# A change to a kernel

A Trainium2 kernel in raw Bass. Each change is traced through the code before it is run; then its result is given, and at the end why.

## The inputs

From the reference program:

~~~python
D_MODEL = 1024
BATCH = 1
SEQ = 512
DEPTH = 2
DEC_BATCH = 8
DEC_SEQ = 8
PAST_LEN = 4096
PAGE_SIZE = 128
N_META = 16
RET_HEADS = 4
RET_DK = 256
RET_DV = 512
RET_QK = RET_HEADS * RET_DK
RET_V = RET_HEADS * RET_DV
CHUNK = 128
ROPE_BASE = 10000.0
LRU_WIDTH = 1536
LRU_BLOCKS = 16
LRU_BLOCK = LRU_WIDTH // LRU_BLOCKS
CONV_W = 4
LRU_C = 8.0
EPS = 1e-6
SPLIT_IDX = (RET_QK,
             2 * RET_QK,
             2 * RET_QK + RET_V,
             2 * RET_QK + 2 * RET_V,
             2 * RET_QK + 2 * RET_V + LRU_WIDTH,
             2 * RET_QK + 2 * RET_V + 2 * LRU_WIDTH,
             2 * RET_QK + 2 * RET_V + 2 * LRU_WIDTH + D_MODEL)
IN_COLS = 2 * RET_QK + 2 * RET_V + 2 * LRU_WIDTH + 2 * D_MODEL
kernel_name = "hybrid_retention_rglru_meta_step"
_drawn_inputs = setup_inputs
def setup_inputs(seed: int = 0) -> dict:
    key = jax.random.key(seed)
    ks = jax.random.split(key, 24)
    f32 = jnp.float32
    a0 = jax.random.uniform(ks[12], (DEPTH, LRU_WIDTH), f32, 0.9, 0.999)
    return {
        "x_prompt": jax.random.normal(ks[0], (BATCH, SEQ, D_MODEL), f32),
        "x_sample": jax.random.normal(ks[1], (DEC_BATCH, DEC_SEQ, D_MODEL), f32),
        "state_ret": 0.3 * jax.random.normal(ks[2], (DEPTH, DEC_BATCH, RET_HEADS, RET_DK, RET_DV), f32),
        "state_conv": jax.random.normal(ks[3], (DEPTH, DEC_BATCH, CONV_W - 1, LRU_WIDTH), f32),
        "state_rglru": 0.5 * jax.random.normal(ks[4], (DEPTH, DEC_BATCH, LRU_WIDTH), f32),
        "meta_tokens": jax.random.normal(ks[5], (N_META, D_MODEL), f32),
        "ln_gain": 1.0 + 0.02 * jax.random.normal(ks[6], (DEPTH, D_MODEL), f32),
        "w_in": jax.random.normal(ks[7], (DEPTH, D_MODEL, IN_COLS), f32) * D_MODEL ** -0.5,
        "conv_w": jax.random.normal(ks[8], (DEPTH, CONV_W, LRU_WIDTH), f32) * CONV_W ** -0.5,
        "conv_b": 0.01 * jax.random.normal(ks[9], (DEPTH, LRU_WIDTH), f32),
        "w_r": jax.random.normal(ks[10], (DEPTH, LRU_BLOCKS, LRU_BLOCK, LRU_BLOCK), f32) * LRU_BLOCK ** -0.5,
        "b_r": 0.01 * jax.random.normal(ks[11], (DEPTH, LRU_WIDTH), f32),
        "w_i": jax.random.normal(ks[13], (DEPTH, LRU_BLOCKS, LRU_BLOCK, LRU_BLOCK), f32) * LRU_BLOCK ** -0.5,
        "b_i": 0.01 * jax.random.normal(ks[14], (DEPTH, LRU_WIDTH), f32),
        "lru_lambda": jnp.log(a0) - jnp.log1p(-a0),
        "gn_gain": 1.0 + 0.02 * jax.random.normal(ks[15], (DEPTH, RET_V), f32),
        "w_a": jax.random.normal(ks[16], (DEPTH, RET_V, D_MODEL), f32) * RET_V ** -0.5,
        "w_b": jax.random.normal(ks[17], (DEPTH, LRU_WIDTH, D_MODEL), f32) * LRU_WIDTH ** -0.5,
        "w_o": jax.random.normal(ks[18], (DEPTH, D_MODEL, D_MODEL), f32) * D_MODEL ** -0.5,
        "final_gain": 1.0 + 0.02 * jax.random.normal(ks[19], (D_MODEL,), f32),
    }
def setup_inputs(seed=0):
    import zlib
    import numpy as np
    out = dict(_drawn_inputs(seed))
    spreads = {}
    factors = {'b_r': 23.056, 'b_i': 8.0, 'gn_gain': 6.314, 'final_gain': 8.029}
    for name, (base, spread) in spreads.items():
        noise = np.random.default_rng([zlib.crc32(name.encode()), seed]).standard_normal(out[name].shape)
        drawn = base * np.exp(spread * noise) if base else spread * noise
        out[name] = __import__('jax').numpy.asarray(drawn.astype(out[name].dtype))
    for name, factor in factors.items():
        out[name] = (out[name] * factor).astype(out[name].dtype)
    return out
~~~

## The kernel

This version passes the check below. Parts that the changes do not touch are left out, as marked.

~~~python
import concourse.bass as bass
from concourse import mybir
from contextlib import ExitStack
import numpy as np
D_MODEL, DEPTH, SEQ, N_META = 1024, 2, 512, 16
DEC_BATCH, DEC_SEQ, PAST_LEN = 8, 8, 4096
HEADS, DK, DV = 4, 256, 512
LRU, LRU_BLOCK, CONV_W, LRU_C = 1536, 96, 4, 8.0
EPS, ROPE_BASE = 1e-6, 10000.0
P = 128
TP = N_META + SEQ
TS = DEC_BATCH * DEC_SEQ
T = TP + TS
HALF = T // 2
HALVES = ((0, HALF), (HALF, T))
KT = D_MODEL // P
LT = LRU // P
GROUPS = 4
TB = 5
TAIL = T - 4 * P
TAILP = TP - 4 * P
BLK = [P, P, P, P, TAIL]
RING = 4
AHEAD = 3
S_RING = 4
PAIRS = ((0, 0), (0, 1), (1, 0), (1, 1), (1, 2), (2, 1), (2, 2))
GATE_ROWS = (((0, 0, 96),), ((0, 96, 128), (1, 0, 64)), ((1, 64, 128), (2, 0, 32)), ((2, 0, 128),))
# ... lines 28 to 35 stand in the diff
PAIRED = 2
GROWS = 6
ORDER = (0, 2, 4, 6, 1, 3, 5, 7)
RAW = 4
# ... lines 40 to 47 stand in the diff
C_D4 = 2 * T
# ... lines 49 to 55 stand in the diff
L_CB = L_CW + LT * CONV_W
L_BR = L_CB + LT
L_BI = L_BR + LT
L_LAM = L_BI + LT
L_CST = L_LAM + LT
L_H0 = L_CST + LT * DEC_BATCH * 3
L_W = L_H0 + LT * DEC_BATCH
SEQS = 1 + DEC_BATCH
def constants():
# ... lines 65 to 72 left out
    log_g = np.log1p(-(2.0 ** (-5.0 - np.arange(HEADS))))
# ... lines 74 to 77 left out
    for h in range(HEADS):
        x = np.arange(TP)[None, :] - p[:, None]
        decay[h] = np.where(x >= 0, np.exp(log_g[h] * np.maximum(x, 0)), 0) * scale
        d = r[None, :] - r[:, None]
        ok = (d >= 0) & (seq[None, :] == seq[:, None])
        c[:TAIL, C_D4 + h * TAIL:C_D4 + (h + 1) * TAIL] = np.where(ok, np.exp(log_g[h] * np.maximum(d, 0)), 0) * scale
        for j in range(4):
            c[:, C_KD + h * TB + j] = np.exp(log_g[h] * (TP - 1 - P * j - p)) * scale
# ... lines 86 to 91 stand in the diff
    return c, decay
class Phase:
    def __init__(self, before, passes, units, jobs):
# ... lines 95 to 108 left out
        self.after = (self.job0 + passes * len(ring), self.unit0 + passes * units, self.full0 + passes * full)
# ... lines 110 to 139 left out
    at = (0, 0, 0)
# ... lines 141 to 143 left out
        at = out[name].after
# ... lines 145 to 147 left out
def trunk(nc, x_in, w_units, gate_w, packs, final_gain, consts, decay, state_ret,
# ... lines 149 to 151 left out
    MUL, ADD, SUB = ALU.mult, ALU.add, ALU.subtract
    ds = bass.ds
    ctx = ExitStack()
    with ctx:
# ... lines 156 to 160 left out
        def alias(name, of_offset, shape, dt=f32):
            return nc.alloc_sbuf_tensor_at(name, shape, dt, offset=of_offset)
# ... lines 163 to 168 left out
        cst = keep("cst", [P, C_W])
# ... lines 170 to 184 left out
        region = (top[0] + 31) // 32 * 32
        def place(plan, start):
            at, out = start, {}
            for name, shape, dt in plan:
                at = (at + 31) // 32 * 32
                out[name] = (at, nc.alloc_sbuf_tensor_at(name, shape, dt, offset=at))
                at += int(np.prod(shape[1:])) * 4
            assert at <= nc.sbuf_usable_end, (at, nc.sbuf_usable_end)
            return out
        R = place([("qk", [P, 4, T], f32), ("qk_hi", [P, 4, T], f32r), ("vo", [P, TB * 512], f32),
                   ("vtok_lo", [P, TB, DV], f32r), ("vtok_hi", [P, TB, DV], f32r),
# ... lines 196 to 201 stand in the diff
                              "sc", "sc_hi", "zz", "qz", "S"))
        qk_lo = alias("qk_lo", R["qk"][0], [P, 4, T], f32r)
        ktok_lo = alias("ktok_lo", R["ktok"][0], [P, TB, DK], f32r)
        sc_lo = alias("sc_lo", R["sc"][0], [P, SC_W], f32r)
        oa = alias("oa", R["qk"][0], [P, 4, T])
# ... lines 207 to 213 stand in the diff
                    ("xc", [P, 3, T], f32), ("zl", [P, 3, T], f32), ("rr", [P, 3, T], f32),
# ... lines 215 to 224 stand in the diff
        sg_at = (nc.sbuf_usable_end - KT * T * 4) // 32 * 32
        assert sg_at >= Lr["gw"][0] and sg_at >= Mr["xT"][0] + KT * T * 4
        sg = alias("sg", sg_at, [P, KT, T])
        Nr = place([("sq", [P, 2, T], f32), ("sqs", [P, KT // 2, T], f32)], region)
        sq, sqs = (Nr[n][1] for n in ("sq", "sqs"))
        assert region + (2 + KT // 2) * T * 4 <= R["vo"][0]
# ... lines 231 to 245 left out
        pair = [ctx.enter_context(nc.psum_tensor(f"bank{i}", [P, 2 * 512], f32)) for i in range(RING // 2)]
        pair += [ctx.enter_context(nc.psum_tensor(n, [P, 2 * 512], f32)) for n in ("sums", "last")]
        bank = [pair[i // 2][:, i % 2 * 512:i % 2 * 512 + 512] for i in range(RING)]
        sums = [pair[2][:, 0:512], pair[2][:, 512:1024]]
        v_last, o_last = pair[3][:, 0:512], pair[3][:, 512:1024]
        grown = sums + [v_last, o_last]
        kt_bank = [sums[0], sums[1], sums[0]]
        def sem(name):
            return ctx.enter_context(nc.semaphore(name))
        unit_in = [sem(f"unit_in{i}") for i in range(RING)]
        unit_hi, unit_lo, unit_done = sem("unit_hi"), sem("unit_lo"), sem("unit_done")
        psum_full = sem("psum_full")
        bank_free = [sem(f"bank_free{i}") for i in range(RING)]
        const_in, trig_in, ones_ready, x_ready, x_stored, x_again = (sem(n) for n in (
            "const_in", "trig_in", "ones_ready", "x_ready", "x_stored", "x_again"))
        gain_in = sem("gain_in")
        xgh_ready, xg_ready = sem("xgh_ready"), sem("xg_ready")
        x_init = [sem(f"x_init{i}") for i in range(KT // 2)]
        sq_ready, sqs_ready, sum_ready, std_ready, xnf_ready, xnh_ready, xn_ready = (sem(n) for n in (
            "sq_ready", "sqs_ready", "sum_ready", "std_ready", "xnf_ready", "xnh_ready", "xn_ready"))
        lam_ready, lamexp_ready, par_ready = sem("lam_ready"), sem("lamexp_ready"), sem("par_ready")
        oapl_ready = sem("oapl_ready")
        qz_clear = sem("qz_clear")
        lp_in, dec_in, qk_ready = sem("lp_in"), sem("dec_in"), sem("qk_ready")
        qkh_ready, qkl_ready, kt_full, kt_free, kt_ready, kth_ready = (sem(n) for n in (
            "qkh_ready", "qkl_ready", "kt_full", "kt_free", "kt_ready", "kth_ready"))
        vth_ready, scm_ready, sch_ready, zero_ready, rest_ready, scr_in, st_in = (sem(n) for n in (
            "vth_ready", "scm_ready", "sch_ready", "zero_ready", "rest_ready", "scr_in", "st_in"))
        v_tail_full, v_tail_ready = sem("v_tail_full"), sem("v_tail_ready")
        zt_ready, ktok_ready, vtok_ready, sc_ready = (sem(n) for n in (
            "zt_ready", "ktok_ready", "vtok_ready", "sc_ready"))
        oraw_ready, o_last_full, var_ready, rsd_ready, on_ready = (sem(n) for n in (
            "oraw_ready", "o_last_full", "var_ready", "rsd_ready", "on_ready"))
# ... lines 279 to 284 stand in the diff
        gwh_ready, gwl_ready, xch_ready, xcl_ready = (sem(n) for n in (
            "gwh_ready", "gwl_ready", "xch_ready", "xcl_ready"))
        gw_free, gw_in = sem("gw_free"), [sem("gw_in0"), sem("gw_in1")]
        xb_ready, xc_ready, zlt_ready, i_ready, at_ready, sqrt_ready, ob_ready = (sem(n) for n in (
            "xb_ready", "xc_ready", "zlt_ready", "i_ready", "at_ready", "sqrt_ready", "ob_ready"))
        gate_free, mix_in = sem("gate_free"), [sem("mix_in0"), sem("mix_in1")]
        lru_left = sem("lru_left")
        lru_out, obh_ready, obl_ready = sem("lru_out"), sem("obh_ready"), sem("obl_ready")
        ga_ready, ga_used, gb_ready = sem("ga_ready"), sem("ga_used"), sem("gb_ready")
        mg_ready, mgh_ready, mgl_ready = sem("mg_ready"), sem("mgh_ready"), sem("mgl_ready")
        y_ready, y_stored, passed = sem("y_ready"), sem("y_stored"), sem("passed")
        def wait_job(eng, ph, l, it, name):
            p = PH[ph]
            if p.ends[name]:
                eng.wait_ge(unit_done, l * UNITS_LAYER + it * p.units + (p.unit0 + p.nth[name]))
            else:
                eng.wait_ge(psum_full, l * FULL_LAYER + it * p.full + (p.full0 + p.nth[name]))
        def apart(eng):
            eng.sem_inc(passed, 1)
        def psum_of(ph, name):
            return bank[PH[ph].index[name] % RING]
        def freed(ph, name):
            return bank_free[PH[ph].index[name] % RING]
        def wait_bank(eng, ph, l, it, name):
            p = PH[ph]
            n = p.index[name]
            eng.wait_ge(bank_free[n % RING], l * (JOBS_LAYER // RING) + it * (p.count // RING)
                        + ((p.job0 + n) // RING + 1))
        GROUP = [2] + [4] * DEPTH
# ... lines 314 to 326 left out
        def split_hi(act, ph, l, it, i):
# ... lines 328 to 332 left out
            act.activation(w_hi[:, n % RING, :], w_raw[:, n % RING, :], ACT.Copy).then_inc(unit_hi, 1)
        def split_lo(dve, ph, l, it, i):
# ... lines 335 to 339 left out
            dve.tensor_tensor(w_lo[:, n % RING, :], w_raw[:, n % RING, :], w_hi[:, n % RING, :].bitcast(f32),
                              SUB).then_inc(unit_lo, 1)
# ... lines 342 to 412 left out
        def _(pool):
# ... lines 414 to 423 left out
            for l in range(0, DEPTH):
# ... lines 425 to 431 left out
                for h in range(0, HEADS):
# ... lines 433 to 435 left out
                    def load_state(n):
                        s, b = n % S_RING, ORDER[n]
                        src = state_ret[ds(l, 1), b, ds(h, 1), :].rearrange("l h (c p) e -> p (l h c) e", c=2)
                        pool.dma_start(S[:, s, :, :], src).then_inc(s_in[s], 16)
                    def store_state(n):
                        s, b = n % S_RING, ORDER[n]
                        dst = ret_s[ds(l, 1), b, ds(h, 1), :].rearrange("l h (c p) e -> p (l h c) e", c=2)
                        pool.dma_start(dst, S[:, s, :, :]).then_inc(s_out[s], 16)
# ... lines 444 to 448 left out
                    for pair in range(S_RING // PAIRED):
                        pool.wait_ge(s_upd, hh * (DEC_BATCH // PAIRED) + (pair + 1))
# ... lines 451 to 453 left out
                        for n in range(pair * PAIRED, pair * PAIRED + PAIRED):
                            pool.wait_ge(s_out[n], (hh * uses(n) + 1) * 16)
                            apart(pool)
                            load_state(n + S_RING)
                    power(slice(0, 4), P, hh * 2 + 1)
                    power(slice(4, 5), P, hh * 2 + 2)
                    for k in range(3):
                        what = (slice(None),) + PIECES[k]
                        pool.wait_ge(oah_ready, hh * len(PIECES) + (k + 1))
# ... lines 463 to 469 stand in the diff
                    for pair in range(S_RING // PAIRED, DEC_BATCH // PAIRED):
                        pool.wait_ge(s_upd, hh * (DEC_BATCH // PAIRED) + (pair + 1))
# ... lines 472 to 474 left out
                    for s in range(S_RING):
# ... lines 476 to 478 left out
                def load_gates(g):
# ... lines 480 to 482 left out
                    dst = gw[:, g % 2, :, :].rearrange("p a (q c) -> p a q c", q=4)
                    for to, q, r0, r1, c0, c1 in GATE_RECTS:
# ... lines 485 to 491 stand in the diff
                    pool.wait_ge(gw_free, l * 6 + g + 2)
                    for tiles_done, parts in ((2, ((0, 0, 96, 128), (0, 1, 0, 96), (1, 1, 64, 128))), (3, ((1, 2, 0, 64),))):
# ... lines 494 to 509 left out
                pool.wait_ge(ob_ready, l * LT + LT)
# ... lines 511 to 525 left out
            pool.wait_ge(dec_in, 16 * (DEPTH * HEADS + 1))
            pool.wait_ge(x_stored, 16 * (DEPTH - 1))
        @block.scalar
        def _(act):
# ... lines 530 to 548 left out
            def first_hi(i):
                act.wait_ge(unit_in[i], 16)
                act.activation(w_hi[:, i, :], w_raw[:, i, :], ACT.Copy).then_inc(unit_hi, 1)
# ... lines 552 to 569 left out
            for l in range(0, DEPTH):
                root(l)
                def norm_hi(k):
                    act.wait_ge(xnf_ready, l * KT + (k + 1))
                    act.activation(xn_hi[:, k, :], xnf[:, k % 2, :], ACT.Copy).then_inc(xnh_ready, 1)
                if l == 0:
                    first_hi(2)
                for h in range(0, HEADS):
# ... lines 578 to 585 left out
                    for i in range(11):
                        if i == 4:
                            act.wait_ge(qk_ready, hh * 2 + 2)
                            act.activation(qk_hi[:, 2:4, :], qk[:, 2:4, :], ACT.Copy).then_inc(qkh_ready, 1)
                        if i >= 8:
                            tanh_z(i)
                        if i == 7:
                            act.wait_ge(v_tail_full, hh + 1)
                            act.activation(vtok_hi[0:TAIL, 4, :], v_last[0:TAIL, :], ACT.Copy).then_inc(vth_ready, 1)
                        split_hi(act, "R", l, h, i)
                        if h == 0:
                            for k in NORM_AT.get(i, ()):
# ... lines 598 to 604 stand in the diff
                            act.activation(ktok_hi[0:TAIL, 4, :], ktok[0:TAIL, 4, :], ACT.Copy)
                            act.drain().then_inc(kth_ready, 1)
# ... lines 607 to 616 left out
                    for j in range(4):
                        name = ("inner", j)
                        wait_job(act, "R", l, h, name)
                        act.activation(o_tok[:, j, :], psum_of("R", name)[:, :], ACT.Copy)\
# ... lines 621 to 633 stand in the diff
                        act.wait_ge(oa_ready, hh * len(PIECES) + (k + 1))
                        what = (slice(None),) + piece
                        act.activation(oa_hi[what], oa[what], ACT.Copy).then_inc(oah_ready, 1)
# ... lines 637 to 639 left out
                act.wait_ge(ret_stored, l * HEADS + (HEADS + 1))
# ... lines 641 to 644 left out
                def xb(it, g, t):
# ... lines 646 to 652 left out
                    for n, (a, b) in enumerate(HALVES):
                        name = (("proj", g, t), n)
                        wait_job(act, "L", l, it, name)
                        ps = psum_of("L", name)
                        if n == 0:
                            act.activation(xpad[:, t, 3:3 + HALF], ps[:, 0:HALF], ACT.Copy)\
                               .then_inc(freed("L", name), 1)
                        else:
                            act.activation(xpad[:, t, 3 + HALF:3 + TP], ps[:, 0:TP - HALF], ACT.Copy)
                            act.activation(xpad[:, t, TP + 3:].rearrange("p (b x) -> p b x", b=DEC_BATCH)[:, :, 3:],
                                           ps[:, TP - HALF:HALF].rearrange("p (b x) -> p b x", b=DEC_BATCH),
                                           ACT.Copy).then_inc(freed("L", name), 1)
# ... lines 665 to 670 left out
                def high_xc(gg, t):
                    act.wait_ge(xc_ready, gg * 3 + (t + 2))
                    apart(act)
                    act.activation(xc_hi[:, t, :], xc[:, t, :], ACT.Copy).then_inc(xch_ready, 1)
# ... lines 675 to 807 left out
        def _(dve):
# ... lines 809 to 818 left out
            def add_square(n, k, cols=slice(0, T), count=None):
                if k % GROUP[n]:
                    part = sqs[:, k // GROUP[n], cols]
# ... lines 822 to 842 left out
            for l in range(0, DEPTH):
# ... lines 844 to 855 left out
                def norm(k):
# ... lines 857 to 861 left out
                    if k >= 1:
                        dve.wait_ge(xnh_ready, l * KT + k)
                        dve.tensor_tensor(xn_lo[:, k - 1, :], xnf[:, (k - 1) % 2, :],
                                          xn_hi[:, k - 1, :].bitcast(f32), SUB).then_inc(xn_ready, 1)
                for h in range(0, HEADS):
                    hh = l * HEADS + h
                    def grow(pair, c):
                        dve.wait_ge(grown_full, hh * GROWS + (pair * 2 + c + 1))
                        for i in range(PAIRED):
                            s = (pair * PAIRED + i) % S_RING
                            dve.wait_ge(s_in[s], (hh * (DEC_BATCH // S_RING) + 1) * 16)
                            dve.scalar_tensor_tensor(S[:, s, c, :], S[:, s, c, :], cst[:, ds(h + C_G8, 1)],
                                                     grown[i][:, :], MUL, ADD).then_inc(grown_free, 1)
                        if c == 1:
                            dve.drain().then_inc(s_upd, 1)
                    def grow_four(c):
                        dve.wait_ge(grown_full, hh * GROWS + (4 + c + 1))
                        for s in range(S_RING):
                            dve.wait_ge(s_in[s], (hh * (DEC_BATCH // S_RING) + 2) * 16)
                            dve.scalar_tensor_tensor(S[:, s, c, :], S[:, s, c, :], cst[:, ds(h + C_G8, 1)],
                                                     grown[s][:, :], MUL, ADD).then_inc(grown_free, 1)
                            if c == 1 and s % PAIRED:
                                dve.drain().then_inc(s_upd, 1)
                    def silu(i, which=(0, 1)):
                        for n in which:
# ... lines 887 to 890 left out
                            dve.scalar_tensor_tensor(zz[:, i - 8, a:b], zz[:, i - 8, a:b], 1.0,
                                                     psum_of("R", name)[:, 0:HALF], ADD, MUL)\
                               .then_inc(freed("R", name), 1)
                    dve.drain()
                    cos_now, sin_now = (trig[:, 0, :], trig[:, 1, :]) if h == 0 else (cos, sin)
                    for i in range(11):
                        turn = rot_k if h == 0 and i == 3 else rot
                        if i < 4:
                            at = i // 2 * 2
                            for n, (a, b) in enumerate(HALVES):
                                name = (("proj", i), n)
                                wait_job(dve, "R", l, h, name)
                                ps = psum_of("R", name)[:, 0:HALF]
                                if i % 2 == 0:
                                    dve.tensor_tensor(qk[:, at, a:b], ps, cos_now[:, a:b], MUL)
                                    dve.tensor_tensor(qk[:, at + 1, a:b], ps, sin_now[:, a:b], MUL)\
                                       .then_inc(freed("R", name), 1)
                                else:
                                    dve.tensor_tensor(turn[:, 0, a:b], ps, sin_now[:, a:b], MUL)
                                    dve.tensor_tensor(turn[:, 1, a:b], ps, cos_now[:, a:b], MUL)\
                                       .then_inc(freed("R", name), 1)
# ... lines 912 to 916 left out
                            if i == 1:
                                dve.wait_ge(const_in, 32)
                                dve.wait_ge(qz_clear, l + 1)
                                for c in range(2):
                                    for g in range(2):
                                        at = g * (QUAD + DEC_SEQ) + 16
                                        dve.tensor_tensor(
                                            qz[:, c, :].rearrange("p (j r) -> p j r", j=4)[:, :, at:at + DEC_SEQ],
                                            qk[:, c, TP:T].rearrange("p (j r) -> p j r", j=4)
# ... lines 926 to 931 stand in the diff
                                dve.wait_ge(ret_stored, hh + 1)
                        elif i == 9:
# ... lines 934 to 949 left out
                        if i == 7:
                            dve.wait_ge(vth_ready, hh * TB + 1)
                            dve.tensor_tensor(vtok_lo[0:TAIL, 4, :], v_last[0:TAIL, :],
                                              vtok_hi[0:TAIL, 4, :].bitcast(f32), SUB).then_inc(v_tail_ready, 1)
                        if i != 9:
                            split_lo(dve, "R", l, h, i)
                        if h == 0:
                            for k in {1: (0, 1), 2: (2,), 3: (3, 4), 4: (5, 6), 5: (7, 8)}.get(i, ()):
# ... lines 958 to 963 stand in the diff
                            dve.tensor_tensor(qk_lo[:, 2:4, :], qk[:, 2:4, :], qk_hi[:, 2:4, :].bitcast(f32), SUB)
                            dve.drain().then_inc(qkl_ready, 1)
                            dve.wait_ge(kth_ready, hh + 1)
                            dve.tensor_tensor(ktok_lo[:, 0:4, :], ktok[:, 0:4, :], ktok_hi[:, 0:4, :].bitcast(f32), SUB)
                            dve.tensor_tensor(ktok_lo[0:TAIL, 4, :], ktok[0:TAIL, 4, :],
                                              ktok_hi[0:TAIL, 4, :].bitcast(f32), SUB)
                            dve.drain().then_inc(ktok_ready, 1)
                        if i == 7:
                            for n, j in enumerate(VALUE_ORDER[1:]):
                                dve.wait_ge(vth_ready, hh * TB + (n + 2))
                                dve.tensor_tensor(vtok_lo[:, j, :], v_bank(j)[:, :], vtok_hi[:, j, :].bitcast(f32),
                                                  SUB).then_inc(freed("R", ("v", j)), 1)
# ... lines 976 to 984 stand in the diff
                                name = ("score", n)
                                wait_job(dve, "R", l, h, name)
                                j, a, b, _ = SCORE_JOBS[n][0]
                                made = dve.tensor_tensor(sc[:, SC_OFF[j] + a:SC_OFF[j] + b],
# ... lines 989 to 995 stand in the diff
                                last.rearrange("p (j r) -> p j r", j=4)[:, :, 16:32],
                                ps[0:TAIL, TAILP:TAIL].rearrange("p (j r) -> p j r", j=4),
                                cst[0:TAIL, ds(h * TAIL + (C_D4 + TAILP), TS)].rearrange("p (j r) -> p j r", j=4),
                                MUL).then_inc(freed("R", name), 1)
# ... lines 1000 to 1008 left out
                    def variance(j, last):
                        rows = P
                        dve.wait_ge(oraw_ready, hh * TB + (j + 1))
# ... lines 1012 to 1022 left out
                    def low_oa(k):
                        what = (slice(None),) + PIECES[k]
                        dve.wait_ge(oah_ready, hh * len(PIECES) + (k + 1))
                        dve.tensor_tensor(oa_lo[what], oa[what], oa_hi[what].bitcast(f32), SUB).then_inc(oal_ready, 1)
                    def gate(c, a, b, ps):
                        return dve.scalar_tensor_tensor(oa[:, c, a:b], ps, gn_half[:, ds(h * 4 + c, 1)], zz[:, c, a:b],
                                                        MUL, MUL)
                    for j in range(4):
                        variance(j, j == 3)
                    dve.wait_ge(rsd_ready, hh * 2 + 1)
# ... lines 1033 to 1038 stand in the diff
                        gate(c, 0, 4 * P, psum_of("R", ("oT", c))[:, :]).then_inc(freed("R", ("oT", c)), 1)
                        dve.drain().then_inc(oa_ready, 1)
                        if c == 0:
                            dve.wait_ge(rsd_ready, hh * 2 + 2)
                            normalize(4).then_inc(on_ready, 1)
                    ps, last = psum_of("R", ("oT", 3)), psum_of("R", ("oT", 4))
# ... lines 1045 to 1049 left out
                    gate(3, 0, HALF, ps[:, 0:HALF]).then_inc(freed("R", ("oT", 3)), 1)
# ... lines 1051 to 1061 left out
                    dve.tensor_scalar(samples(oa[:, 3, TP:T]), transposed(3), gain, None, MUL)\
                       .then_inc(freed("R", ("oT", 4)), 1)
# ... lines 1064 to 1074 left out
                    for m in range(KT):
                        for n, (a, b) in enumerate(HALVES):
                            name = (("wa", m), n)
                            wait_job(dve, "R", l, h, name)
                            if h == 0:
                                dve.tensor_copy(acc[:, m, a:b], psum_of("R", name)[:, 0:HALF])\
                                   .then_inc(freed("R", name), 1)
                            else:
                                dve.tensor_tensor(acc[:, m, a:b], psum_of("R", name)[:, 0:HALF], acc[:, m, a:b], ADD)\
                                   .then_inc(freed("R", name), 1)
# ... lines 1085 to 1089 left out
                dve.wait_ge(ret_stored, l * HEADS + (HEADS + 1))
# ... lines 1091 to 1184 left out
                for it in range(0, 2):
                    for g in range(2):
                        gg = l * GROUPS + it * 2 + g
                        last = None if (it, g) == (0, 0) else (it - 1 + g, 1 - g)
# ... lines 1189 to 1311 left out
        def _(pe):
# ... lines 1313 to 1323 left out
            def project(ph, l, it, tile, i, which=(0, 1), left=None):
                x_hi, x_lo = left or (xn_hi, xn_lo)
                wait_unit(ph, l, it, i)
                for n in which:
# ... lines 1328 to 1330 left out
                    ps = psum_of(ph, name)[:, 0:HALF]
# ... lines 1332 to 1334 left out
            def project_first(ph, l, it, ready, first=0, left=None, sums_at=None, behind=3):
                x_hi, x_lo = left or (xn_hi, xn_lo)
# ... lines 1337 to 1354 left out
            def square_sums(n, which=(0, 1)):
                parts = KT // GROUP[n]
                for i in which:
                    a, b = HALVES[i]
                    for part in range(parts):
                        if part < parts - 1 or n < DEPTH:
                            pe.wait_ge(sqs_ready, added(n, (part + 1) * GROUP[n] - 1))
# ... lines 1362 to 1366 left out
            def three_of(ps, left_hi, left_lo, right_hi, right_lo, first, last):
                pe.matmul(ps, left_hi, right_hi, start=first, stop=False)
                pe.matmul(ps, left_lo, right_hi, start=False, stop=False)
                return pe.matmul(ps, left_hi, right_lo, start=False, stop=last)
            pe.wait_ge(ones_ready, 1)
            for l in range(0, DEPTH):
                for h in range(0, HEADS):
                    hh = l * HEADS + h
                    def cross(part):
                        for c in range(2):
                            for n in range(part * S_RING, part * S_RING + S_RING):
                                s, b = n % S_RING, ORDER[n]
                                at = b // 2 * QUAD
# ... lines 1380 to 1388 stand in the diff
                        for i in range(PAIRED):
                            ins = growth(i, ORDER[pair * PAIRED + i], c)
                        ins.then_inc(grown_full, 1)
                    def growth(i, b, c):
                        rows = slice(b % 4 * ROWS, b % 4 * ROWS + 3 * DEC_SEQ)
                        return pe.matmul(grown[i][:, :], kst[rows, b // 4, c * P:c * P + P], vst[rows, b // 4, :],
                                         start=True, stop=True)
                    def grow_four(c):
                        pe.wait_ge(grown_free, hh * (2 * DEC_BATCH) + (DEC_BATCH + c * S_RING + 1))
# ... lines 1398 to 1407 left out
                    def values(u):
                        wait_unit("R", l, h, 4 + u)
                        for j in VALUE_ORDER:
# ... lines 1411 to 1413 left out
                            elif u == 0:
                                pe.wait_ge(grown_free, hh * (2 * DEC_BATCH) + 1)
# ... lines 1416 to 1457 left out
                    for n, parts in enumerate(SCORE_JOBS):
                        name = ("score", n)
                        wait_bank(pe, "R", l, h, name)
                        for j, a, b, to in parts:
                            rows = BLK[j]
                            for c in range(2):
                                left, queries = slice(j * P, j * P + rows), slice(j * P + a, j * P + b)
# ... lines 1465 to 1472 left out
                    for i in range(4):
                        name = ("inner", i)
                        wait_bank(pe, "R", l, h, name)
                        for j in range(i + 1):
                            at = slice(SC_OFF[j] + (i - j) * P, SC_OFF[j] + (i - j) * P + P)
                            ins = three_of(psum_of("R", name)[:, :], sc_hi[:, at], sc_lo[:, at],
                                           vtok_hi[:, j, :], vtok_lo[:, j, :], j == 0, j == i)
# ... lines 1480 to 1508 stand in the diff
                        wait_bank(pe, "R", l, h, name)
                        for j in range(4):
                            ins = pe.transpose(psum_of("R", name)[:, j * P:j * P + P],
                                               o_tok[:, j, c * P:c * P + P], ident)
# ... lines 1513 to 1536 left out
                        if m % 4 == 0:
                            grow_four(m // 4)
                pe.wait_ge(grown_free, (l + 1) * (HEADS * 2 * DEC_BATCH) + 1)
# ... lines 1540 to 1546 stand in the diff
                        if which < 3:
                            if which == 0 and gg >= 1:
                                pe.wait_ge(gate_free, 6 * gg - 1 + gate)
                            elif which:
                                pe.wait_ge(gate_free, 6 * gg + 2 * (which - 1) + 1 + gate)
                        for n, (a, b) in enumerate(HALVES):
                            if which == 3:
                                name = (("gate", g, 3, gate), n)
                                wait_bank(pe, "L", l, it, name)
                                ps = psum_of("L", name)[:, 0:HALF]
                            else:
                                name = ("apart", g, which, gate, n)
                                ps = pair[2 + gate][:, n * 512:n * 512 + HALF]
# ... lines 1560 to 1582 left out
                for m in range(KT):
# ... lines 1584 to 1586 left out
                    for n, (a, b) in enumerate(HALVES):
                        name = (("wb", m), n)
                        wait_bank(pe, "B", l, 0, name)
                        for k in range(LT):
                            if m == 0 and n == 0:
                                pe.wait_ge(obl_ready, l * LT + (k + 1))
# ... lines 1593 to 1612 left out
    return np.concatenate(parts, axis=1)
# ... lines 1614 to 1658 left out
    for at, name in ((L_CB, "conv_b"), (L_BR, "b_r"), (L_BI, "b_i"), (L_LAM, "lru_lambda")):
# ... lines 1660 to 1662 left out
    ins = {
        "x": x.T.reshape(KT, P, T).transpose(1, 0, 2).reshape(P, KT * T),
        "w_units": weight_stream(a["w_in"], a["w_a"], a["w_b"], a["w_o"]),
        "gate_w": gate_blocks(a["w_r"], a["w_i"]),
        "packs": packs,
        "final_gain": tiles(a["final_gain"]),
# ... lines 1669 to 1693 left out
~~~

## The check

Each version is built for the chip and then run in the instruction-level simulator with its race detector on. The run must end, and the outputs must be finite and agree with the reference within bounds. A version can fail by a data race, a semaphore race, a deadlock, NaN or inf, wrong values, a read of memory that it has not written, or a refusal by the build. The simulator fills memory that was never written with NaN and refuses most reads of bytes that still belong to an earlier tile.

## Change 1, to the kernel above

~~~diff
--- before.py
+++ after.py
@@ -28,8 +28,8 @@
 GATE_RECTS = ((1, 0, 96, 128, 96, 128), (1, 2, 96, 128, 0, 64), (1, 1, 0, 64, 96, 128), (1, 3, 0, 64, 0, 64),
               (2, 3, 64, 128, 64, 128), (2, 5, 64, 128, 0, 32), (2, 4, 0, 32, 64, 128), (2, 6, 0, 32, 0, 32),
               (0, 0, 0, 128, 0, 128), (3, 6, 0, 128, 0, 128))
-SCORE_JOBS = (((0, 0, 264, 0),), ((0, 264, 528, 0),), ((1, 0, 400, 0),), ((2, 0, 272, 0),),
-              ((3, 0, 144, 0), (4, 0, TAIL, 144)))
+SCORE_JOBS = (((0, 0, 256, 0),), ((0, 256, 512, 0),), ((1, 0, 384, 0),), ((2, 0, 256, 0),),
+              ((3, 0, 128, 0), (4, 0, TAIL, 128)))
 KEY_BLOCKS = ((0, 1), (2, 3), (4,))
 STACK = 4
 QUAD = 32
@@ -40,8 +40,8 @@
 VALUE_ORDER = (4, 0, 1, 2, 3)
 PIECES = ((0, slice(0, 4 * P)), (1, slice(0, 4 * P)), (2, slice(0, 4 * P)), (3, slice(0, HALF)),
           (slice(0, 3), slice(4 * P, T)), (3, slice(HALF, T)))
-SC_OFF = (0, 592, 1056, 1392, 1600)
-SC_W = 1600 + P
+SC_OFF = (0, 512, 896, 1152, 1280)
+SC_W = 1280 + P
 ROWS = 32
 XPAD = TP + 3 + DEC_BATCH * (DEC_SEQ + 3)
 C_COS, C_SIN = 0, T
@@ -49,7 +49,8 @@
 C_KD = C_D4 + HEADS * TAIL
 C_GQ = C_KD + HEADS * TB
 C_G8 = C_GQ + HEADS * DEC_SEQ
-C_ID = C_G8 + HEADS
+C_QT = C_G8 + HEADS
+C_ID = C_QT + HEADS * TAILP
 C_W = C_ID + P
 L_LN, L_GN = 0, KT
 L_CW = L_GN + HEADS * 4
@@ -86,6 +87,7 @@
         c[:TAILP, C_KD + h * TB + 4] = np.exp(log_g[h] * (TAILP - 1 - r[:TAILP])) * scale
         c[TAILP:TAIL, C_KD + h * TB + 4] = np.exp(log_g[h] * (DEC_SEQ - 1 - (r[TAILP:] - TAILP) % DEC_SEQ)) * scale
         c[:, C_GQ + h * DEC_SEQ:C_GQ + (h + 1) * DEC_SEQ] = np.exp(log_g[h] * (np.arange(DEC_SEQ) + 1))
+        c[:, C_QT + h * TAILP:C_QT + (h + 1) * TAILP] = np.exp(log_g[h] * (np.arange(TAILP) - (TAILP - 1)))
         c[:, C_G8 + h] = np.exp(log_g[h] * DEC_SEQ)
     c[:, C_ID:C_ID + P] = np.eye(P)
     decay[HEADS] = decay[0]
@@ -196,6 +198,8 @@
                    ("ktok", [P, TB, DK], f32), ("ktok_hi", [P, TB, DK], f32r),
                    ("kst", [P, 2, DK], f32r), ("vst", [P, 2, DV], f32r), ("kst3", [P, DK], f32r),
                    ("sc", [P, SC_W], f32), ("sc_hi", [P, SC_W], f32r),
+                   ("behind", [P, 6 * DV - 2 * SC_W], f32), ("qt", [P, 2, TAILP], f32), ("qt_hi", [P, 2, TAILP], f32r),
+                   ("qt_lo", [P, 2, TAILP], f32r),
                    ("zz", [P, 4, T], f32), ("qz", [P, 2, DEC_BATCH * QUAD], f32), ("S", [P, S_RING, 2, DV], f32)], region)
         qk, qk_hi, vo, vtok_lo, vtok_hi, ktok, ktok_hi, kst, vst, kst3, sc, sc_hi, zz, qz, S = (
             R[n][1] for n in ("qk", "qk_hi", "vo", "vtok_lo", "vtok_hi", "ktok", "ktok_hi", "kst", "vst", "kst3",
@@ -207,7 +211,9 @@
         oa_lo = alias("oa_lo", R["qk"][0], [P, 4, T], f32r)
         oa_hi = alias("oa_hi", R["qk_hi"][0], [P, 4, T], f32r)
         rot = alias("rot", R["zz"][0], [P, 2, T])
-        Sp = alias("Sp", R["sc"][0], [P, 2, DV])
+        S_hi, S_lo = alias("S_hi", R["sc"][0], [P, 2, DV], f32r), alias("S_lo", R["sc"][0] + 2 * DV * 4, [P, 2, DV], f32r)
+        Sp = alias("Sp", R["sc"][0] + 4 * DV * 4, [P, 2, DV])
+        qt, qt_hi, qt_lo = R["qt"][1], R["qt_hi"][1], R["qt_lo"][1]
         vst3 = alias("vst3", R["vo"][0] + 4 * DV * 4, [P, DV], f32r)
         o_tok = vo[:, :].rearrange("p (j e) -> p j e", j=TB)
         Lr = place([("ob", [P, LT, T], f32), ("xpad", [P, 3, XPAD], f32), ("ct", [P, 624], f32),
@@ -215,10 +221,11 @@
                     ("ii", [P, 3, T], f32), ("aa", [P, 3, T], f32),
                     ("gw", [P, 2, 2, 4 * P], f32), ("gw_hi", [P, 2, 4 * P], f32r), ("gw_lo", [P, 2, 4 * P], f32r),
                     ("xc_hi", [P, 3, T], f32r), ("xc_lo", [P, 3, T], f32r),
-                    ("mix_hi", [P, 2, T], f32r)], region)
+                    ("mix_hi", [P, T], f32r)], region)
         ob, xpad, ct, xc, zl, rr, ii, aa, gw, gw_hi, gw_lo, xc_hi, xc_lo, mix_hi = (Lr[n][1] for n in (
             "ob", "xpad", "ct", "xc", "zl", "rr", "ii", "aa", "gw", "gw_hi", "gw_lo", "xc_hi", "xc_lo", "mix_hi"))
-        mix_lo = alias("mix_lo", Lr["ob"][0] + (LT - 3) * T * 4, [P, 2, T], f32r)
+        mix_hi = [mix_hi, alias("mix_hi1", Lr["ob"][0] + (LT - 1) * T * 4, [P, T], f32r)]
+        mix_lo = [alias(f"mix_lo{i}", Lr["ob"][0] + (LT - 3 + i) * T * 4, [P, T], f32r) for i in range(2)]
         ob_lo = alias("ob_lo", Lr["ob"][0], [P, LT, T], f32r)
         Mr = place([("ob_hi", [P, LT, T], f32r), ("xT", [P, KT, T], f32)], Lr["xpad"][0])
         ob_hi, xT = Mr["ob_hi"][1], Mr["xT"][1]
@@ -279,6 +286,7 @@
         s_in = [sem(f"s_in{i}") for i in range(S_RING)]
         s_out = [sem(f"s_out{i}") for i in range(S_RING)]
         s_upd, sp_ready, sp_out = sem("s_upd"), sem("sp_ready"), sem("sp_out")
+        spx_hi, spx_lo, tail_full, tail_ready = sem("spx_hi"), sem("spx_lo"), sem("tail_full"), sem("tail_ready")
         grown_full, grown_free = sem("grown_full"), sem("grown_free")
         oa_ready, oah_ready, oal_ready, r_done, ret_stored = (sem(n) for n in (
             "oa_ready", "oah_ready", "oal_ready", "r_done", "ret_stored"))
@@ -463,7 +471,7 @@
                         apart(pool)
                         pool.tensor_tensor(oa_lo[what], oa[what], oa_hi[what].bitcast(f32), SUB).then_inc(oapl_ready, 1)
                     pool.dma_start(dec[:, :], decay[ds(h + 1, 1)].rearrange("o p w -> (o p) w")).then_inc(dec_in, 16)
-                    pool.wait_ge(sp_ready, hh * 2 + 2)
+                    pool.wait_ge(sp_ready, hh + 1)
                     apart(pool)
                     dst = ret_p[ds(l, 1), ds(h, 1), :].rearrange("l h (c p) e -> p (l h c) e", c=2)
                     pool.dma_start(dst, Sp[:, :, :]).then_inc(sp_out, 16)
@@ -485,7 +493,7 @@
                         pool.dma_start(dst[r0:r1, :, to, c0:c1], src[r0:r1, :, q, c0:c1]).then_inc(gw_in[g % 2], 16)
                 def mix(g, to, tile, r0, r1, which):
                     left, right = (mix_hi, xc_hi) if which == 0 else (mix_lo, xc_lo)
-                    pool.dma_start(left[r0:r1, to, :].bitcast(f32), right[r0:r1, tile, :].bitcast(f32))\
+                    pool.dma_start(left[to][r0:r1, :].bitcast(f32), right[r0:r1, tile, :].bitcast(f32))\
                         .then_inc(mix_in[to], 16)
                 def mixes(g):
                     gg = l * GROUPS + g
@@ -598,7 +606,9 @@
                                 norm_hi(k)
                         if i == 2:
                             act.wait_ge(qk_ready, hh * 2 + 1)
-                            act.activation(qk_hi[:, 0:2, :], qk[:, 0:2, :], ACT.Copy).then_inc(qkh_ready, 1)
+                            act.activation(qt_hi[:, :, :], qt[:, :, :], ACT.Copy)
+                            act.activation(qk_hi[:, 0:2, :], qk[:, 0:2, :], ACT.Copy)
+                            act.drain().then_inc(qkh_ready, 1)
                         if i == 5:
                             act.wait_ge(kt_ready, hh + 1)
                             act.activation(ktok_hi[:, 0:4, :], ktok[:, 0:4, :], ACT.Copy)
@@ -621,13 +631,13 @@
                            .then_inc(freed("R", name), 1)
                         act.drain().then_inc(oraw_ready, 1)
                     for c in range(2):
-                        name = ("state", c)
-                        wait_job(act, "R", l, h, name)
-                        act.activation(Sp[:, c, :], psum_of("R", name)[:, :], ACT.Copy).then_inc(freed("R", name), 1)
-                        act.drain().then_inc(sp_ready, 1)
-                        if c == 0:
-                            act.wait_ge(o_last_full, hh + 1)
-                            act.activation(o_tok[:, 4, :], o_last[:, :], ACT.Copy).then_inc(oraw_ready, 1)
+                        act.wait_ge(tail_full, hh + 1)
+                        act.activation(Sp[:, c, :], sums[c][:, :], ACT.Copy).then_inc(tail_ready, 1)
+                    for c in range(2):
+                        wait_job(act, "R", l, h, ("state", c))
+                        act.activation(S_hi[:, c, :], psum_of("R", ("state", c))[:, :], ACT.Copy).then_inc(spx_hi, 1)
+                    act.wait_ge(o_last_full, hh + 1)
+                    act.activation(o_tok[:, 4, :], o_last[:, :], ACT.Copy).then_inc(oraw_ready, 1)
                     for k, piece in enumerate(PIECES):
                         if k in (3, 5):
                             tanh_z(11, (k // 5,))
@@ -926,6 +936,9 @@
                                             [:, :, g * DEC_SEQ:g * DEC_SEQ + DEC_SEQ],
                                             cst[:, ds(h * DEC_SEQ + C_GQ, DEC_SEQ)].rearrange("p (o t) -> p o t", o=1)
                                             .to_broadcast([P, 4, DEC_SEQ]), MUL)
+                                dve.tensor_tensor(qt[:, :, :], qk[:, 0:2, 4 * P:TP],
+                                                  cst[:, h * TAILP + C_QT:(h + 1) * TAILP + C_QT]
+                                                  .rearrange("p (o t) -> p o t", o=1).to_broadcast([P, 2, TAILP]), MUL)
                             if i % 2:
                                 dve.drain().then_inc(qk_ready, 1)
                             if i == 3:
@@ -958,6 +971,7 @@
                                 norm(k)
                         if i == 2:
                             dve.wait_ge(qkh_ready, hh * 2 + 1)
+                            dve.tensor_tensor(qt_lo[:, :, :], qt[:, :, :], qt_hi[:, :, :].bitcast(f32), SUB)
                             dve.tensor_tensor(qk_lo[:, 0:2, :], qk[:, 0:2, :], qk_hi[:, 0:2, :].bitcast(f32), SUB)
                         if i == 5:
                             dve.wait_ge(qkh_ready, hh * 2 + 2)
@@ -976,9 +990,7 @@
                             dve.drain().then_inc(vtok_ready, 1)
                         if i == 9:
                             grow(1, 0)
-                            for j in range(3):
-                                dve.memset(sc[:, SC_OFF[j + 1] - TS:SC_OFF[j + 1]], 0.0)
-                            dve.memset(sc[:, SC_OFF[4] - TS:SC_W], 0.0)
+                            dve.memset(sc[:, SC_OFF[4]:SC_W], 0.0)
                             dve.drain()
                             dve.wait_ge(dec_in, hh * 16 + 16)
                             for n in range(len(SCORE_JOBS)):
@@ -989,7 +1001,7 @@
                                                          psum_of("R", name)[:, 0:b - a], dec[:, a:b], MUL)
                                 if n < len(SCORE_JOBS) - 1:
                                     made.then_inc(freed("R", name), 1)
-                            last, ps = sc[0:TAIL, SC_OFF[4]:SC_W], psum_of("R", name)[:, 144:144 + TAIL]
+                            last, ps = sc[0:TAIL, SC_OFF[4]:SC_W], psum_of("R", name)[:, P:P + TAIL]
                             dve.tensor_tensor(last[:, 0:TAILP], ps[0:TAIL, 0:TAILP],
                                               cst[0:TAIL, ds(h * TAIL + C_D4, TAILP)], MUL)
                             dve.tensor_tensor(
@@ -1033,6 +1045,15 @@
                     for j in range(4):
                         normalize(j)
                     dve.drain().then_inc(on_ready, 1)
+                    for c in range(2):
+                        dve.wait_ge(spx_hi, hh * 2 + c + 1)
+                        dve.tensor_tensor(S_lo[:, c, :], psum_of("R", ("state", c))[:, :], S_hi[:, c, :].bitcast(f32),
+                                          SUB).then_inc(spx_lo, 1)
+                    for c in range(2):
+                        dve.wait_ge(tail_ready, hh * 2 + c + 1)
+                        dve.tensor_tensor(Sp[:, c, :], psum_of("R", ("state", c))[:, :], Sp[:, c, :], ADD)\
+                           .then_inc(freed("R", ("state", c)), 1)
+                    dve.drain().then_inc(sp_ready, 1)
                     variance(4, True)
                     for c in range(3):
                         wait_job(dve, "R", l, h, ("oT", c))
@@ -1380,9 +1401,7 @@
                                 if c == 0:
                                     pe.wait_ge(s_in[s], (hh * (DEC_BATCH // S_RING) + (n // S_RING + 1)) * 16)
                                 ins = pe.matmul(o_last[at:at + QUAD, :], qz[:, c, b * QUAD:b * QUAD + QUAD],
-                                                S[:, s, c, :], start=(n < 4 and c == 0), stop=(n >= 4 and c == 1))
-                        if part == DEC_BATCH // S_RING - 1:
-                            ins.then_inc(o_last_full, 1)
+                                                S[:, s, c, :], start=(n < 4 and c == 0), stop=(n >= 4 and c == 1 and at > 0))
                     def grow(pair, c):
                         n = pair * 2 + c
                         pe.wait_ge(grown_free, hh * (2 * DEC_BATCH) + (n * PAIRED + 1))
@@ -1480,29 +1499,29 @@
                         done("R", name, ins)
                     pe.wait_ge(ktok_ready, hh + 1)
                     pe.wait_ge(rest_ready, hh + 1)
-                    def prompt_tail(c):
-                        wait_bank(pe, "R", l, h, ("state", c))
-                        pe.matmul(psum_of("R", ("state", c))[:, :], kst3[:, c * P:c * P + P], vst3[:, :],
-                                  start=True, stop=False)
                     def prompt_state(c):
                         name = ("state", c)
                         cols = slice(c * P, c * P + P)
+                        wait_bank(pe, "R", l, h, name)
                         for j in range(4):
                             ins = three_of(psum_of("R", name)[:, :], ktok_hi[:, j, cols], ktok_lo[:, j, cols],
-                                           vtok_hi[:, j, :], vtok_lo[:, j, :], False, j == 3)
+                                           vtok_hi[:, j, :], vtok_lo[:, j, :], j == 0, j == 3)
                         done("R", name, ins)
                     at = slice(SC_OFF[4], SC_W)
                     three_of(o_last[:, :], sc_hi[0:TAIL, at], sc_lo[0:TAIL, at],
                              vtok_hi[0:TAIL, 4, :], vtok_lo[0:TAIL, 4, :], False, False)
-                    for j in range(4):
-                        at = slice(SC_OFF[j] + (4 - j) * P, SC_OFF[j] + (4 - j) * P + TAIL)
-                        three_of(o_last[0:TAIL, :], sc_hi[:, at], sc_lo[:, at],
-                                 vtok_hi[:, j, :], vtok_lo[:, j, :], False, False)
-                    prompt_tail(0)
-                    prompt_tail(1)
+                    pe.wait_ge(grown_free, hh * (2 * DEC_BATCH) + DEC_BATCH + 1)
+                    for c in range(2):
+                        ins = pe.matmul(sums[c][:, :], kst3[:, c * P:c * P + P], vst3[:, :], start=True, stop=True)
+                    ins.then_inc(tail_full, 1)
                     prompt_state(0)
+                    prompt_state(1)
                     cross(1)
-                    prompt_state(1)
+                    for c in range(2):
+                        pe.wait_ge(spx_lo, hh * 2 + c + 1)
+                        ins = three_of(o_last[0:TAILP, :], qt_hi[:, c, :], qt_lo[:, c, :], S_hi[:, c, :], S_lo[:, c, :],
+                                       False, c == 1)
+                    ins.then_inc(o_last_full, 1)
                     pe.wait_ge(on_ready, hh * 2 + 1)
                     for c in range(4):
                         name = ("oT", c)
@@ -1540,7 +1559,7 @@
                 apart(pe)
                 def gates(it, g, which):
                     gg = l * GROUPS + it * 2 + g
-                    x_hi, x_lo = [(xc_hi[:, 0], xc_lo[:, 0]), (mix_hi[:, 0], mix_lo[:, 0]), (mix_hi[:, 1], mix_lo[:, 1]),
+                    x_hi, x_lo = [(xc_hi[:, 0], xc_lo[:, 0]), (mix_hi[0], mix_lo[0]), (mix_hi[1], mix_lo[1]),
                                   (xc_hi[:, 2], xc_lo[:, 2])][which]
                     cols = slice(which * P, which * P + P)
                     for gate in range(2):
~~~

### Trace

1. Hunks in order.
 - `SCORE_JOBS`, `SC_OFF`, `SC_W` shrink: the scores cover only queries 0..511, plus the tail block.
 - `C_QT` adds 4·16 = 64 columns to `cst`.
 - R region: `sc`/`sc_hi` narrow; `behind`, `qt`, `qt_hi`, `qt_lo` are new.
 - `S_hi`, `S_lo` and a moved `Sp` alias the `sc` area.
 - L region: `mix_hi` becomes one tile plus an alias in `ob[11]`; `mix_lo` becomes a list.
 - New semaphores `spx_hi`, `spx_lo`, `tail_full`, `tail_ready`; Pool waits `sp_ready` at hh+1; `mix` indexes lists.
 - ACT: `qt_hi`, two `Sp` copies from `sums`, two `S_hi` copies.
 - DVE: `qt`, `qt_lo`, a smaller memset, `S_lo`, `Sp` add.
 - PE: stop flag in `cross`, tail product in `sums`, restarted state, last product into `o_last[0:TAILP]`; `gates` operands.

2. Score layout. TAIL = 592 − 512 = 80 and TAILP = 16. Blocks take 512, 384, 256, 128 and 128 columns, so offsets 0, 512, 896, 1152, 1280 and end 1408 are exact. `inner` i=0, j=0 reads 0..128; i=2, j=1 reads 640..768; i=3, j=3 reads 1152..1280. Each range is filled by the jobs. The last job puts 128 plus 80 columns in one bank, and DVE reads `P:P + TAIL`, which matches `to` = 128. Are the unwritten quad columns of the tail clean? `dve.memset(sc[:, SC_OFF[4]:SC_W], 0.0)` clears all 128. Closed.

3. The algebra. Tail query 512+r against key s needs g^(512+r−s). State keys carry g^(527−s)·scale, and `C_QT` gives g^(r−15); the product is g^(512+r−s)·scale. r=0 gives g^−15, r=8 g^−7, r=15 g^0. The state product covers only j = 0..3, and block 4 already reaches rows 0..15 through `sc`. No key is counted twice. `Sp` is the state plus the `kst3`/`vst3` tail, as before. Values agree.

4. Overlays, in floats from `sc`: `sc` 0..1408, `sc_hi` 1408..2816, `behind` 256 wide, ending at 3072 = 6·512. `S_hi` is 0..1024, `S_lo` 1024..2048, `Sp` 2048..3072. Does ACT overwrite `sc_hi` while PE reads it? ACT waits `tail_full`, carried by a matmul after every `inner` and the tail-score product. The Trainium skill's TensorE page says matmuls start and end in program order, so those reads are over. `S_hi` and `S_lo` come later still. Closed.

5. Old `Sp` store against the next head. `Sp` is now rewritten first by `sc_hi`, not `sc`. The wait on `sp_out` is in left-out lines. The passing version had `Sp` at the start of `sc`, which DVE rewrites in the score step, so DVE's first score must be ordered after that store; the `sc_hi` copy consumes DVE's scores, so it comes after too. PE reads of `S_hi`/`S_lo` precede the next head's projections, which DVE awaits by `wait_job`. The exact unseen line decides nothing more.

6. `sums`. `pe.wait_ge(grown_free, hh * (2 * DEC_BATCH) + DEC_BATCH + 1)` asks hh·16+9. The base is 1, as the first grow wait hh·16+1 shows; four pair grows add 2 each, so 9 needs all eight DVE reads finished. The next writer of `sums` is `grow_four(0)` in the `wa` loop. Has ACT finished reading by then? DVE waits `tail_ready`, later produces `oa` and some of its low parts, and the `wa` products consume those. This orders PE after ACT. No bank conflict.

7. State banks. ACT copies the state, then `spx_hi`; DVE waits hh·2+c+1 before its own read. The only `freed` is on DVE's final add, one per job as before. While ACT reads state 1, DVE may read state 0: consecutive jobs mod 4, different banks. `tail_ready` precedes DVE's in-place `Sp` read. The subtract and the add each have one PSUM input and one SBUF input, which is legal. The final drain raises `sp_ready` once per head, and Pool asks hh+1: 1 at hh=0, 4 at hh=3, 8 at hh=7.

8. Deadlock. PE stalls on `spx_lo` before `o_last_full`. DVE gets there after `rsd_ready` for blocks 0..3, which Pool's `power` gives after its first load loop; that loop needs pair grows, not `cross(1)`. Must `grow(1, 1)` on DVE precede? Its line is left out, but `cross(1)` needs slots reloaded after `s_upd`, and the passing version needed `cross(1)` before `variance(4, True)`. The new DVE block stands directly before that call, after only the printed normalizations, so the grow lies earlier. ACT does tail, state, then `o_last`, the order in which PE produces them. `oT` 2 reuses the bank of state 0, freed by DVE independently. No cycle.

9. `o_last`. `ORDER` puts n = 0..3 at b = 0, 2, 4, 6, thus `at` = 0, 32, 64, 96, each started once. Does any later start clear bits? The tail and `cross(1)` products do not start, nor does the last product on rows 0..15. The Trainium skill's PSUM page keeps bits per quadrant and column, so rows 0..15 add. Rows 16..31 end without a stop flag; that page says `last_mm` has no effect and permits a synchronised read of a partial sum. Closed on the arithmetic.

10. `qt`. DVE writes it at i=1 from `qk[:, 0:2, 512:528]` after the `const_in` wait that guards the neighbouring `qz` multiply, with shapes [P,2,16]. `qk_ready` follows a drain. ACT makes `qt_hi` and drains before `qkh_ready`; DVE makes `qt_lo` at i=2, and the i=5 drain precedes `qkl_ready`. Old `qt` reads by PE end before this head's projection. At a new layer the bytes lie near 79360 from `region`, inside `xT` tile 6, as part of `rot` does, which DVE also writes at i=1. The reader of tile 6 is therefore already behind that point for the second half; its left-out reads cannot be checked column by column.

11. Space. Old R is 108800 bytes and old L about 109216. New R is 108800 − 1152, new L 109216 − 2368, and `cst` adds 256 to both. Both end below the old L end. If the space was tight, `sg` now starts 256 bytes inside `gw_lo`; the assert allows `sg` from `gw` onward, and those 256 bytes of `gw_lo` have the same final matmul as `xc_hi`. Closed.

12. `mix_hi1` in `ob[11]`. `mix_lo` already occupied `ob[9]` and `ob[10]`. Gate product 2 reads both `mix_lo[1]` and `mix_hi[1]`. Output tile 2 needs rows from that product, so a finished `ob[11]` follows its read. The left-out lines hold the `ob` write; nothing printed writes it early. The four `mix` DMAs fill rows 0..127 of both tiles. List entries are 2-D, like `xc_hi[:, 0]`.

13. No fault is established. The riskiest new access is ACT's write of `Sp` over `sc_hi`, closed by `act.wait_ge(tail_full, hh + 1)`; next is `ob[11]`, whose writer is unseen. A pass is forecast, with a race in those aliases as the remainder.

Verdict before the run: it passes the check (chance of passing: 81 in 100).

### Result

The version passed the check. It also gave the right result on a Trainium2 chip.

## Why change 1 passed

A near version failed with a data race:

~~~text
RaceCondition: Single-core race (core 0)
WRITE(Sp_101) without proper synchronization with prior op READ(sc_hi_84) which is PE instruction #561, but this WRITE is only synchronized with PE instructions through #558.
Prior Instruction I-8780 :  PE Matmult out=[dt.float32@last_set+512:[[1024, 128], [1, 512]]] in=[dt.float32r@vtok_lo_76_set+2048:[[2560, 80], [1, 512]], dt.float32r@sc_hi_84_set+1280:[[1408, 80], [1, 128]]] start_tensor_calc=False stop_tensor_calc=False tile_size=(128, 128) tile_position=(0, 0) 
[cut]
~~~

From that version to this one:

~~~diff
--- before.py
+++ after.py
@@ -1402,5 +1402,5 @@
                                     pe.wait_ge(s_in[s], (hh * (DEC_BATCH // S_RING) + (n // S_RING + 1)) * 16)
                                 ins = pe.matmul(o_last[at:at + QUAD, :], qz[:, c, b * QUAD:b * QUAD + QUAD],
-                                                S[:, s, c, :], start=(n < 4 and c == 0), stop=False)
+                                                S[:, s, c, :], start=(n < 4 and c == 0), stop=(n >= 4 and c == 1 and at > 0))
                     def grow(pair, c):
                         n = pair * 2 + c
@@ -1508,11 +1508,11 @@
                                            vtok_hi[:, j, :], vtok_lo[:, j, :], j == 0, j == 3)
                         done("R", name, ins)
+                    at = slice(SC_OFF[4], SC_W)
+                    three_of(o_last[:, :], sc_hi[0:TAIL, at], sc_lo[0:TAIL, at],
+                             vtok_hi[0:TAIL, 4, :], vtok_lo[0:TAIL, 4, :], False, False)
                     pe.wait_ge(grown_free, hh * (2 * DEC_BATCH) + DEC_BATCH + 1)
                     for c in range(2):
                         ins = pe.matmul(sums[c][:, :], kst3[:, c * P:c * P + P], vst3[:, :], start=True, stop=True)
                     ins.then_inc(tail_full, 1)
-                    at = slice(SC_OFF[4], SC_W)
-                    three_of(o_last[:, :], sc_hi[0:TAIL, at], sc_lo[0:TAIL, at],
-                             vtok_hi[0:TAIL, 4, :], vtok_lo[0:TAIL, 4, :], False, False)
                     prompt_state(0)
                     prompt_state(1)
~~~

The weakest place is the alias `Sp`. It now starts at `R["sc"][0] + 4 * DV * 4`, so it covers floats 2048 to 3072 from `sc`, while `sc_hi` covers 1408 to 2816. ACT's copies from `sums` therefore overwrite `sc_hi` behind one wait, `act.wait_ge(tail_full, hh + 1)`.

That wait is enough here because PE issues the last `sc_hi` reader, `three_of(o_last[:, :], sc_hi[0:TAIL, at], ...)`, before the two `sums` matmuls, and `tail_full` rides on the second. The Trainium skill's TensorE page says matmuls start and complete in program order, so the increment covers all earlier reads.

In the near version `tail_full` came first and the `three_of` after it. The message names that pair: a write of `Sp_101` against PE #561, which reads `sc_hi` at +1280 with `vtok_lo`, with PE known only through #558. The third product of `three_of` is three instructions after #558, so #558 is likely the matmul carrying `tail_full`. The tail columns of `sc_hi` are floats 2688 to 2816, inside `Sp` half c = 1 (2560 to 3072).

The deciding order comes from the code and that page. The stop-flag line does not order these accesses.

The trace in hindsight. The forecast was right. Step 4 decided it: `tail_full` is "carried by a matmul after every `inner` and the tail-score product", and the near version lacks exactly that order for the tail-score product.

Step 10 is false: it puts `qt` "inside `xT` tile 6, as part of `rot` does". `xT` spans bytes 56832 to 75776 from `region`; `qt` starts at 79360 and `rot` at 79744, both past its end. Recounted, `qt` falls in the bytes of `gw` (73888 to 82080).

Steps 5, 8 and 12 leaned on left-out lines for the `sp_out` wait, `grow(1, 1)` and the `ob` write. Steps 7 and 8 took the order of the unprinted job list. The simulator pass settles those doubts for the checker.

To carry over. When a buffer is moved onto an operand of queued matmuls, check that the semaphore guarding its first write is incremented by the last reader of those bytes, by a matmul issued after it, or by an instruction ordered behind either by a wait or an explicit drain.
